# A change to a kernel

A Trainium2 kernel in raw Bass. Each change is traced through the code before it is run; then its result is given, and at the end why.

## The inputs

From the reference program:

~~~python
D_MODEL = 1024
BATCH = 1
SEQ = 1024
DEPTH = 1
DEC_BATCH = 1
DEC_SEQ = 32
PAST_LEN = 256
CHUNK = 64
N_META = 16
HEAD_DIM = 64
A_HEADS = 8
A_KV_HEADS = 2
A_GROUP = A_HEADS // A_KV_HEADS
A_WINDOW = 128
A_WIN_CHUNKS = A_WINDOW // CHUNK
B_HEADS = 8
SB_BLOCK = 128
ROPE_THETA = 10000.0
N_GROUPS = 4
EXPERTS_PER_GROUP = 8
N_EXPERTS = N_GROUPS * EXPERTS_PER_GROUP
TOP_K = 2
D_EXPERT = 512
MOE_BLOCK = 128
LN_EPS = 1e-5
NEG_INF = -1e30
ALPHA = (2 * DEPTH) ** 0.25
BETA_INIT = (8 * DEPTH) ** -0.25
A_Q = A_HEADS * HEAD_DIM
A_KV = A_KV_HEADS * HEAD_DIM
B_W = B_HEADS * HEAD_DIM
OFF_QA = 0
OFF_KA = OFF_QA + A_Q
OFF_VA = OFF_KA + A_KV
OFF_QB = OFF_VA + A_KV
OFF_KB = OFF_QB + B_W
OFF_VB = OFF_KB + B_W
OFF_GA = OFF_VB + B_W
OFF_GB = OFF_GA + D_MODEL
IN_W = OFF_GB + D_MODEL
kernel_name = 'hybrid_swa_sink_stickbreak_hmoe_stream'
~~~

The reference program's inputs, by name, type and shape:

~~~text
x_prompt: float32 [1, 1024, 1024]
x_sample: float32 [1, 32, 1024]
cache_a_k: float32 [1, 1, 128, 2, 64]
cache_a_v: float32 [1, 1, 128, 2, 64]
cache_b_k: float32 [1, 1, 256, 8, 64]
cache_b_v: float32 [1, 1, 256, 8, 64]
meta_tokens: float32 [16, 1024]
w_in: float32 [1, 1024, 4352]
attn_sinks: float32 [1, 8]
w_oa: float32 [1, 512, 1024]
w_ob: float32 [1, 512, 1024]
w_out: float32 [1, 1024, 1024]
ln1_g: float32 [1, 1024]
ln1_b: float32 [1, 1024]
w_router_group: float32 [1, 1024, 4]
b_router_group: float32 [1, 4]
w_router_expert: float32 [1, 1024, 32]
b_router_expert: float32 [1, 32]
w_gate: float32 [1, 32, 1024, 512]
w_up: float32 [1, 32, 1024, 512]
w_down: float32 [1, 32, 512, 1024]
ln2_g: float32 [1, 1024]
ln2_b: float32 [1, 1024]
~~~

## The kernel

This version passes the check below. Parts that the changes do not touch are left out, as marked.

~~~python
from contextlib import ExitStack
import concourse.bass as bass
from concourse import mybir
ALU = mybir.AluOpType
ACT = mybir.ActivationFunctionType
AX = mybir.AxisListType
F32 = mybir.dt.float32
F32R = mybir.dt.float32r
I32 = mybir.dt.int32
U32 = mybir.dt.uint32
P = 128
D = 1024
SEQ, DEC, META, PAST = 1024, 32, 16, 256
TOK = SEQ + DEC + META
LIVE = SEQ + DEC
SAM, MET = SEQ, SEQ + DEC
KD = D // P
# ... lines 18 to 22 left out
NE, NG, EPG = 32, 4, 8
DE = 512
MAXBLK = NE + 2 * LIVE // P
# ... lines 26 to 31 left out
NCH = 18
# ... lines 33 to 53 left out
NUNIT = len(UNITS)
UPP = NUNIT // PAIRS
BW = META + 3 * P
# ... lines 57 to 61 left out
def closes(n):
    return n == NUNIT or UNITS[n][2] == 0
# ... lines 64 to 73 left out
NGATE = 2 * KD
NTHIRD = 3 * NGATE
# ... lines 76 to 79 left out
GATE_OF = {n: gates_by(n) - 1 for n in range(NUNIT) if gates_by(n) > gates_by(n - 1)}
# ... lines 81 to 83 left out
NTL = NT + 1
NR = NG + NE
# ... lines 86 to 92 stand in the diff
YB = 5
HH = DE // 2
# ... lines 95 to 97 left out
K_IOTA = K_SMASK + NH * DEC
K_TOK = K_IOTA + MAXBLK + 1
K_HALF = K_TOK + NTL
K_N = K_HALF + 1
def rows_of(t):
    return P if t < NT else DEC
def build(nc, io):
    with ExitStack() as ctx:
# ... lines 106 to 108 left out
        h_rows = nc.dram_tensor("h_rows", [LIVE, D], F32, kind="Internal").ap()
        gates = nc.dram_tensor("gates", [KD, P, 2, LIVE], F32, kind="Internal").ap()
        y_rows = nc.dram_tensor("y_rows", [MAXBLK * P, D], F32, kind="Internal").ap()
        class Region:
            def __init__(self, base):
                self.at = base
            def take(self, name, shape, dt=F32):
                n = 4
                for k in shape[1:]:
                    n *= k
                t = nc.alloc_sbuf_tensor_at(name, shape, dt, offset=self.at)
                self.at += (n + 31) // 32 * 32
                assert self.at <= limit, (name, self.at, limit)
                return t
            def split(self, name, shape):
                hi = self.take(name + "_hi", shape, F32R)
                raw = nc.alloc_sbuf_tensor_at(name + "_raw", shape, F32, offset=self.at)
                return raw, hi, self.take(name + "_lo", shape, F32R)
        ps = ctx.enter_context(nc.psum_tensor("ps", [P, 8, 512], F32))
        keep = Region((nc.sbuf_base + 31) // 32 * 32)
        const = keep.take("const", [P, K_N])
        ident, ntri, nones, sup, ones, blkmask, rot = (const[:, k:k + P] for k in range(0, 7 * P, P))
# ... lines 131 to 133 left out
        iota = const[:, K_IOTA:K_IOTA + MAXBLK + 1]
        sinks = keep.take("sinks", [P, NH])
        sinks_s = keep.take("sinks_s", [P, 2])
        base = keep.at
# ... lines 138 to 183 left out
        nc_u = work - NCH * TOK * 4
# ... lines 185 to 198 left out
        r = Region(base)
        oraw, ohi, olo = r.split("wout", [P, KD, D])
# ... lines 201 to 206 stand in the diff
        ms_hi = [r.take(f"ms_hi{n}", [P, KD, P], F32R) for n in range(2)]
        ms_lo = [r.take(f"ms_lo{n}", [P, KD, P], F32R) for n in range(2)]
        xn = [r.take(f"xn{n}", [P, D]) for n in range(2)]
        hT = r.take("hT", [P, KD, P])
# ... lines 211 to 219 stand in the diff
        g2 = r.take("g2", [P, D])
        b2 = r.take("b2", [P, D])
        wr = r.take("wr", [P, KD, NR])
# ... lines 223 to 241 stand in the diff
        tile_i = r.take("tile_i", [P, NTL, 2], I32)
# ... lines 243 to 254 stand in the diff
        ydest = r.take("ydest", [P, NTL, 2], I32)
        scratch_end = r.at
# ... lines 257 to 271 left out
        yb = r.take("yb", [P, D])
        assert r.at <= work - 2 * 4096 - 64
# ... lines 274 to 280 stand in the diff
        sems = {}
        def s(name):
            if name not in sems:
                sems[name] = sem(name)
            return sems[name]
# ... lines 286 to 293 left out
        def _(sp):
            for k in range(KD):
                sp.dma_start(xraw[:, k, :], io["xT"][:, k, :]).then_inc(s(f"k_in{k}"), 16)
                if k < 2:
                    sp.dma_start(wraw[k][:], io["w_u"][CHUNKS[k]]).then_inc(s(f"w_in{k}"), 16)
            sp.dma_start(const[:], io["const"]).then_inc(s("const_in"), 16)
            sp.dma_start(cos[:], io["cos"]).then_inc(s("const_in"), 16)
            sp.dma_start(sin[:], io["sin"]).then_inc(s("const_in"), 16)
# ... lines 302 to 338 left out
            for f in range(NTHIRD - LATE):
                put_gate(f)
                c, j = f // 3, f % 3
                if j == 2 and c + 2 < NGATE:
                    sp.dma_start(graw[c % 2][:], io["w_mix"][(c + 2) // 2, c % 2]).then_inc(s(f"gate_in{c % 2}"), 16)
                if 0 <= f // 3 < (MAXBLK - NE) // 2 and f % 3 == 1:
                    g = NE + 2 * (f // 3)
                    sp.dma_start(y_rows[P * g:P * g + 2 * P, :].rearrange("(b p) d -> p b d", p=P),
                                 as_f32(xh[:, 0:1, 0:D]).to_broadcast([P, 2, D])).then_inc(s("stored"), 16)
# ... lines 348 to 355 left out
            for k in range(KD):
                sp.dma_start(oraw[:, k, :], io["w_out"][k]).then_inc(s(f"k_in{k}"), 16)
# ... lines 358 to 361 left out
                    take_gates(k + 2)
            sp.wait_ge(s("x_mm"), 3 * KD)
# ... lines 364 to 393 stand in the diff
                for n in range(3):
                    for q in range(2):
                        sp.wait_ge(s(f"w_used{n}"), 2 * b - 1 + q)
                        load_piece(e, n, q)
            for t in range(NTL):
                M = rows_of(t)
                sp.wait_ge(s("out_done"), t + 1)
                sp.dma_start(io["y"][P * t:P * t + M, :], on[t % 2][0:M, :]).then_inc(s(f"y_out{t % 2}"), 16)
# ... lines 402 to 407 left out
        def _(pe):
# ... lines 409 to 643 left out
            def s_values():
# ... lines 645 to 647 left out
                for a in range(2):
                    rows = slice(HD * a, HD * a + HD)
                    for m in range(PAIRS):
                        h = 2 * m + a
                        o = ps[rows, OUT_B, DEC * m:DEC * m + DEC]
                        for k, v in enumerate((cv_b[:, 0, HD * h:HD * h + HD], cv_b[:, 1, HD * h:HD * h + HD],
                                               vall_m[:, m, rows], vall_s[:, m, rows])):
                            at = P * (4 * a + k) + DEC * m
# ... lines 656 to 709 left out
            for i in range(KD):
                for j in range(3):
# ... lines 712 to 732 stand in the diff
                    last = pe.matmul(ps[0:M, 6, 0:NR], hT[:, k, 0:M], wr[:, k, :], start=k == 0, stop=k == KD - 1)
                last.then_inc(s("r_mm"), 1)
# ... lines 735 to 740 stand in the diff
                    later.insert(0, (seen[b], t0))
                last = pe.matmul(o, sup, chosen[:, t0:t1, :].rearrange("p t e -> p (t e)"), start=True,
                                 stop=not later, skip_group_check=True)
                for n, (x, t) in enumerate(later):
                    last = pe.matmul(o[:, NE * (t - t0):].rearrange("p (t e) -> p t e", e=NE), ones,
                                     x.rearrange("p (o e) -> p o e", o=1).to_broadcast([P, t1 - t, NE]), start=False,
                                     stop=n == len(later) - 1, skip_group_check=True)
                last.then_inc(s("r_pos"), 1)
            def fill_tokens(n0, n1):
                for n in range(n0, n1):
                    M = rows_of(n // 2)
                    pe.wait_ge(s("r_onehot"), n + 1)
                    pe.matmul(ps[:, 7, 0:NCOL], at_slot[n % RING][0:M, :], at_col[n % RING][0:M, :], start=n == 0,
                              stop=n == 2 * NTL - 1, skip_group_check=True).then_inc(s("r_filled"), 1)
            pe.wait_ge(s("m_read"), 3 * KD + 2)
            for t in range(NTL):
                M, n = rows_of(t), t % 2
                pe.wait_ge(s("ms_split"), t + 1)
                if t >= 2:
                    pe.wait_ge(s("r_added"), t - 1)
# ... lines 761 to 787 stand in the diff
                    last = pe.transpose(ps[:, 2 + k // 4, P * (k % 4):P * (k % 4) + P], xg[:, P * k:P * k + P], ident)
# ... lines 789 to 836 left out
        def _(act):
# ... lines 838 to 988 left out
            def hT_drain(t):
                M = rows_of(t)
                act.wait_ge(s("hT_tr"), t + 1)
                if t:
                    act.wait_ge(s("r_mm"), t)
                for c in range(2):
                    act.activation(hT[:, 4 * c:4 * c + 4, 0:M],
                                   ps[:, 4 + c, :].rearrange("p (k m) -> p k m", k=4)[:, :, 0:M], ACT.Copy
                                   ).then_inc(s("hT_out"), 1)
            def normalise(n, M, x):
                act.wait_ge(s("rstd"), 2 * n + 2)
                act.activation(x, x, ACT.Identity, bias=mv[n % 2][0:M, 5:6], scale=mv[n % 2][0:M, 4:5]
                               ).then_inc(s("normed"), 1)
            def route_exp(b):
                t0, t1 = BATCH[b]
                act.wait_ge(s("r_less"), b + 1)
                act.activation(gexp[:, t0:t1, :], gd[:, t0:t1, :], ACT.Exp).then_inc(s("r_exp"), 1)
                act.wait_ge(s("r_gap"), b + 1)
                act.activation(second[:, t0:t1, :], gap[:, t0:t1, :], ACT.Exp).then_inc(s("r_exp"), 1)
            act.wait_ge(s("m_out"), 3 * KD + 1)
            ms_round(0)
            for t in range(NTL):
                if t + 1 < NTL:
# ... lines 1012 to 1021 stand in the diff
                for c in range(2):
                    act.activation(yb[:, 512 * c:512 * c + 512], ps[:, 5 + c, :], ACT.Copy).then_inc(s("y_read"), 1)
                act.wait_ge(s("y_read"), 2 * done)
                act.dma_start(y_rows[bass.ds(P * (done - 1), P), :], yb[:]).then_inc(s("rows_out"), 16)
            def round_third(n, e, pieces=range(4)):
                for q in pieces:
                    if q % 2 == 0:
                        act.wait_ge(s(E_IN[n][q // 2]), E_IN_BEFORE[n][q // 2] + 16 * e + 16)
                    c = slice(PIECE * q, PIECE * q + PIECE)
                    act.activation(e_hi[n][:, c], e_raw[n][:, c], ACT.Copy).then_inc(s("d_hi" if n == 2 else "e_hi"), 1)
# ... lines 1032 to 1059 left out
            def more_blocks(e, b):
                last = act.value_load(last_blk[0:1, bass.ds(e, 1)], min_val=0, max_val=MAXBLK - 1)
                with act.If(last > b):
                    with act.Fori(b + 1, last + 1) as more:
                        drain_y(more)
                        silu(0, more)
                        round_h(0, more)
# ... lines 1067 to 1075 stand in the diff
            act.wait_ge(s("plan"), 3)
            more_blocks(0, 0)
# ... lines 1078 to 1094 left out
        def _(dve):
            steps = [0]
            def link(ins):
                steps[0] += 1
                ins.then_inc(s("dve_step"), 1)
                dve.wait_ge(s("dve_step"), steps[0])
# ... lines 1101 to 1207 left out
            def sticks(n):
# ... lines 1209 to 1212 left out
                if not opens(n):
                    dve.wait_ge(s("b_scan"), 2 * n)
                    first = BW - width(n - 1)
# ... lines 1216 to 1228 left out
                dve.tensor_tensor(wgt[n % 2][:, :, 0:W], x[:, :, BW + 1 - W:BW + 1], x[:, :, BW - W:BW],
                                  ALU.subtract).then_inc(s("b_w"), 1)
            def drain_of(n):
                p, i, lo, hi = UNITS[n]
                tile = NT * p + i
                dve.wait_ge(s("b_pv"), n + 1)
                dve.tensor_copy(U[:, C_QB + p, P * i:P * i + P], ps[:, OUT_B, 0:P]).then_inc(s("b_out"), 1)
# ... lines 1236 to 1244 left out
            for n in range(NUNIT + 1):
                sticks(n)
# ... lines 1247 to 1257 stand in the diff
                dve.wait_ge(s("mix_hi"), i + 1)
                dve.tensor_tensor(mlo[i % 2][:], mraw[i % 2][:], as_f32(mhi[i % 2][:]), ALU.subtract
# ... lines 1260 to 1266 left out
            def mix_of(i, j):
# ... lines 1268 to 1270 left out
                if q == 0:
                    dve.wait_ge(s("gate_mm"), NTHIRD)
# ... lines 1273 to 1280 left out
                dve.tensor_tensor(mT[:, i, cols], mixa[:], mixb[:], ALU.add).then_inc(s("m_out"), 1)
            for i in range(KD):
                for j in range(3):
# ... lines 1284 to 1286 left out
                    if j == 1:
                        dve.wait_ge(s("o_hi"), i + 1)
                        dve.tensor_tensor(olo[:, i, :], oraw[:, i, :], as_f32(ohi[:, i, :]), ALU.subtract
# ... lines 1290 to 1295 stand in the diff
                dve.tensor_tensor(ms_lo[n][:, :, 0:M], mT[:, :, P * t:P * t + M], as_f32(ms_hi[n][:, :, 0:M]),
                                  ALU.subtract).then_inc(s("ms_split"), 1)
            def stats(n, M, x):
# ... lines 1299 to 1304 left out
                dve.tensor_scalar(v[:, 2:3], v[:, 1:2], EPS, None, ALU.add).then_inc(s("var_out"), 1)
                dve.tensor_scalar(v[:, 3:4], v[:, 0:1], -1.0, None, ALU.mult).then_inc(s("var_out"), 1)
            def norm1(t):
                M, n = rows_of(t), t % 2
                h = hkeep[0:M, t, :]
                dve.wait_ge(s("o_mm"), t + 1)
                dve.wait_ge(s(f"xn_in{n}"), 16 * (t // 2) + 16)
                dve.scalar_tensor_tensor(out=halves(h), in0=halves(xn[n][0:M, :]), scalar=ALPHA,
                                         in1=ps[0:M, 2 * n:2 * n + 2, :], op0=ALU.mult, op1=ALU.add
# ... lines 1314 to 1325 stand in the diff
                link(dve.tensor_reduce(out, m, AX.X, ALU.max))
                return order
            def route(b):
                t0, t1 = BATCH[b]
                T, t = t1 - t0, slice(t0, t1)
                dve.wait_ge(s("r_read"), t1)
# ... lines 1332 to 1353 left out
                dve.tensor_reduce(gap[:, t, :], ed2[:, 0:T, :], AX.X, ALU.max).then_inc(s("r_gap"), 1)
                dve.wait_ge(s("r_gap"), b + 1)
                link(dve.tensor_tensor(ed2[:, 0:T, :], ed2[:, 0:T, :], gap[:, t, :].to_broadcast([P, T, EPG]),
                                       ALU.subtract))
                order = first_top(erank[:, t, 1:2], em[:, 0:T, :], ed2[:, 0:T, :], EPG, T)
# ... lines 1359 to 1367 stand in the diff
                if b:
                    link(dve.tensor_reduce(seen[b + 1][:], chosen[:, t, :].rearrange("p t e -> p e t"), AX.X, ALU.add))
                    dve.tensor_tensor(seen[b + 1][:], seen[b + 1][:], seen[b][:], ALU.add).then_inc(s("r_chosen"), 1)
# ... lines 1371 to 1377 left out
            def place(b):
                t0, t1 = BATCH[b]
                T, t = t1 - t0, slice(t0, t1)
                at = ps[:, 6, PLACES:PLACES + NE * T].rearrange("p (t o e) -> p t o e", t=T, o=1)
                dve.wait_ge(s("r_pos"), b + 1)
                dve.tensor_tensor(posx[:, 0:T], onehot[:, t], at.to_broadcast([P, T, 2, NE]), ALU.mult
                                  ).then_inc(s("r_loc"), 1)
                dve.wait_ge(s("r_loc"), b + 1)
                link(dve.tensor_reduce(loc[:, t, :], posx[:, 0:T], AX.X, ALU.add))
# ... lines 1387 to 1394 stand in the diff
                for n in range(n0, n1):
# ... lines 1396 to 1406 stand in the diff
                dve.wait_ge(s("r_exp"), 2 * b + 2)
                link(dve.tensor_reduce(gsum[:, t, :], gexp[:, t, :], AX.X, ALU.add))
                link(dve.scalar_tensor_tensor(out=eden[:, t, :], in0=second[:, t, :], scalar=1.0, in1=gsum[:, t, :],
# ... lines 1410 to 1467 stand in the diff
                        dve.wait_ge(s("d_hi"), 4 * e + (q + 1))
                    else:
                        dve.wait_ge(s("e_hi"), 8 * e + (4 * n + q + 1))
# ... lines 1471 to 1476 stand in the diff
                    dve.wait_ge(s("hb_tr"), 2 * (b - 1) + (half + 1))
# ... lines 1478 to 1480 left out
            def rest_x(b):
                for c in range(2):
                    dve.wait_ge(s("xb_hi"), 2 * b + (c + 1))
                    dve.tensor_tensor(xb_lo[:, 4 * c:4 * c + 4, :], ps[:, 2 + c, :].rearrange("p (k m) -> p k m", k=4),
                                      as_f32(xb_hi[:, 4 * c:4 * c + 4, :]), ALU.subtract
                                      ).then_inc(s("xb_split"), 1)
# ... lines 1487 to 1503 left out
            def more_blocks(e, b):
                last = dve.value_load(last_blk[0:1, bass.ds(e, 1)], min_val=0, max_val=MAXBLK - 1)
                with dve.If(last > b):
                    with dve.Fori(b + 1, last + 1) as more:
                        hidden(0, more, False)
                        rest_h(0, more)
# ... lines 1510 to 1524 stand in the diff
                b = dve.value_load(last_blk[0:1, bass.ds(e - 1, 1)], min_val=0, max_val=MAXBLK - 2) + 1
                new_expert(b, e)
# ... lines 1527 to 1533 stand in the diff
            link(dve.tensor_reduce(yfirst[:], own, AX.X, ALU.add))
            dve.tensor_tensor(ydest[:].rearrange("p t k -> p (t k)"), yfirst[:], loc[:].rearrange("p t k -> p (t k)"),
                              ALU.add).then_inc(s("ydest"), 1)
# ... lines 1537 to 1542 stand in the diff
            for t in range(NTL):
                M, n = rows_of(t), t % YB
# ... lines 1545 to 1555 left out
        def _(pool):
            pool.wait_ge(s("rope_done"), 3 * NROPE)
            pool.tensor_copy(qas_s[:], U[:, C_QA:C_QA + 4, SAM:MET]).then_inc(s("as_staged"), 1)
            for i in range(NT):
                pool.wait_ge(s("a_qhi"), i + 1)
                pool.tensor_tensor(qal[i % 2][:], U[:, C_QA:C_QA + 4, P * i:P * i + P], as_f32(qah[i % 2][:]),
                                   ALU.subtract).then_inc(s("a_qlo"), 1)
# ... lines 1563 to 1569 left out
            def rstd(n, M):
                v = mv[n % 2][0:M]
                pool.wait_ge(s("var_out"), 2 * n + 2)
                pool.tensor_tensor(v[:, 4:5], v[:, 2:3], const[0:M, K_HALF:K_HALF + 1], ALU.pow
                                   ).then_inc(s("rstd"), 1)
                pool.wait_ge(s("rstd"), 2 * n + 1)
# ... lines 1576 to 1581 stand in the diff
                h = hkeep[0:M, t, :]
                rstd(t, M)
                gain(t, h, g1[0:M, :])
                pool.wait_ge(s("gained"), t + 1)
                pool.tensor_tensor(h, h, b1[0:M, :], ALU.add).then_inc(s("h_done"), 1)
            pool.wait_ge(s("rows_out"), 16 * NTL)
            def step(count):
                pool.wait_ge(s("pool_step"), count)
                pool.tensor_tensor(tick[:], zero[0:1, :], zero[0:1, :], ALU.add).then_inc(s("pool_step"), 1)
            def fetch(b, first):
                if not first:
                    column = pool.value_load(blk_i[0:1, 1, bass.ds(b, 1)], min_val=0, max_val=NE * NTL - 1)
# ... lines 1594 to 1601 stand in the diff
                                        in_offset=bass.IndirectOffsetOnAxis(ap=idx[:, 0:1], axis=0)
                                        ).then_inc(s("x_got"), 16)
            def more_blocks(e, b):
                last = pool.value_load(last_blk[0:1, bass.ds(e, 1)], min_val=0, max_val=MAXBLK - 1)
# ... lines 1606 to 1613 stand in the diff
            with pool.Fori(1, NE) as e:
                b = pool.value_load(last_blk[0:1, bass.ds(e - 1, 1)], min_val=0, max_val=MAXBLK - 2) + 1
# ... lines 1616 to 1618 left out
            pool.wait_ge(s("rows_out"), 16 * NTL + 16 * nb)
# ... lines 1620 to 1638 left out
def constants(np):
# ... lines 1640 to 1654 left out
    const = np.concatenate([np.asarray(c, np.float32) for c in cols], axis=1)
# ... lines 1656 to 1660 left out
def lay_out(np, x):
    a = {k: np.asarray(v) for k, v in x.items()}
    const, cos, sin = constants(np)
# ... lines 1664 to 1683 left out
    for k in ("ln1_g", "ln1_b", "ln2_g", "ln2_b"):
# ... lines 1685 to 1691 stand in the diff
    moe[:, 0:2] = gu.transpose(1, 4, 3, 2, 0, 5).reshape(NE, 2, P, GC)
# ... lines 1693 to 1696 left out
def kernel(**inputs):
# ... lines 1698 to 1702 left out
    io = {k: nc.dram_tensor(k, v.shape, mybir.dt.from_np(v.dtype), kind="ExternalInput").ap()
          for k, v in arrays.items()}
    for k, shape in _OUTS.items():
        io[k] = nc.dram_tensor(k, shape, F32, kind="ExternalOutput").ap()
# ... lines 1707 to 1714 left out
    return tuple(np.ascontiguousarray(x) for x in out)
~~~

## The check

Each version is built for the chip and then run in the instruction-level simulator with its race detector on. The run must end, and the outputs must be finite and agree with the reference within bounds. A version can fail by a data race, a semaphore race, a deadlock, NaN or inf, wrong values, a read of memory that it has not written, or a refusal by the build. The simulator fills memory that was never written with NaN and refuses most reads of bytes that still belong to an earlier tile.

## Change 1, to the kernel above

~~~diff
--- before.py
+++ after.py
@@ -86,7 +86,8 @@
 GC = KD * DE
 SILU_SET = "silu_and_others"
 NCOL = NE * NTL
-BATCH = [(0, 4), (4, 7), (7, NTL)]
+BATCH = [(0, 4), (4, 6), (6, NTL)]
+TB = 4
 RING = 4
 PLACES = 64
 PIECE = GC // 4
@@ -201,6 +202,11 @@
         mixa = r.take("mixa", [P, TW])
         mixb = r.take("mixb", [P, TW])
         assert r.at <= nc_u
+        r = Region(base + 2 * 4 * KD * D)
+        lg = r.take("lg", [P, NTL, NR])
+        elm = r.take("elm", [P, TB, NG, EPG])
+        seen = [r.take(f"seen{n}", [P, NE]) for n in range(len(BATCH) + 1)]
+        assert r.at <= nc_u
         r = Region(nc_u)
         hkeep = r.take("hkeep", [P, NTL, D])
         moe_small = r.at
@@ -211,9 +217,9 @@
         g1 = r.take("g1", [P, D])
         assert r.at <= work
         tokens = r.take("tokens", [P, NCOL], I32)
+        ring_at = r.at
         at_col = [r.take(f"at_col{n}", [P, NCOL]) for n in range(RING)]
         count = r.take("count", [P, NCOL])
-        seen = [r.take(f"seen{n}", [P, NE]) for n in range(len(BATCH) + 1)]
         assert r.at <= work
         r = Region(after_m)
         b1 = r.take("b1", [P, D])
@@ -223,19 +229,21 @@
         rbias = r.take("rbias", [P, NR])
         bn = r.take("bn", [P, 2, 6])
         mv = [r.take(f"mv{n}", [P, 6]) for n in range(2)]
-        lg = r.take("lg", [P, NTL, NR])
+        gcol = r.take("gcol", [P, KD])
+        bcol = r.take("bcol", [P, KD])
+        wsum = r.take("wsum", [P, NR])
+        wbias = r.take("wbias", [P, NR])
+        shift = r.take("shift", [P, NR])
         falling = r.take("falling", [P, EPG])
-        gtop, elow, etop, e2top, gsum, eden = (r.take(n, [P, NTL, 1]) for n in ("gtop", "elow", "etop", "e2top", "gsum",
-                                                                               "eden"))
+        gtop, elow, etop, gsum, eden, gap, second = (r.take(n, [P, NTL, 1]) for n in
+                                                     ("gtop", "elow", "etop", "gsum", "eden", "gap", "second"))
         gd, gm, gsel, gexp = (r.take(n, [P, NTL, NG]) for n in ("gd", "gm", "gsel", "gexp"))
-        elm = r.take("elm", [P, 4, NG, EPG])
-        ed, em, ed2 = (r.take(n, [P, 4, EPG]) for n in ("ed", "em", "ed2"))
-        eoh = r.take("eoh", [P, 4, 2, EPG])
+        ed, em, ed2 = (r.take(n, [P, TB, EPG]) for n in ("ed", "em", "ed2"))
+        eoh = r.take("eoh", [P, TB, 2, EPG])
         erank = r.take("erank", [P, NTL, 2])
-        gap, second = (r.take(n, [P, NTL, 1]) for n in ("gap", "second"))
         onehot = r.take("onehot", [P, NTL, 2, NE])
         chosen = r.take("chosen", [P, NTL, NE])
-        posx = r.take("posx", [P, 4, 2, NE])
+        posx = r.take("posx", [P, TB, 2, NE])
         exk = r.take("exk", [P, NTL, 2])
         loc = r.take("loc", [P, NTL, 2])
         prow = r.take("prow", [P, NTL, 2])
@@ -243,12 +251,14 @@
         tile_f = r.take("tile_f", [P, NTL, 2])
         slot = r.take("slot", [P, NTL, 2])
         colx = r.take("colx", [P, NTL, 2])
+        slot_at = r.at
         at_slot = [r.take(f"at_slot{n}", [P, P]) for n in range(RING)]
         cnt_i = r.take("cnt_i", [P, NE], I32)
         nblk = r.take("nblk", [P, NE])
-        cum = [r.take("cum", [P, NE])]
+        total = r.take("total", [P, NE])
         first_row = r.take("first_row", [P, NE])
-        blk = r.take("blk", [1, 4, MAXBLK + 1])
+        reach = r.take("reach", [P, NE])
+        blk = r.take("blk", [P, 4])
         blk_i = r.take("blk_i", [1, 2, MAXBLK + 1], I32)
         last_blk = r.take("last_blk", [1, NE], I32)
         yfirst = r.take("yfirst", [P, 2 * NTL])
@@ -274,7 +284,7 @@
         idx = nc.alloc_sbuf_tensor_at("idx", [P, 1], I32, offset=scratch_end)
         tick = nc.alloc_sbuf_tensor_at("tick", [1, 1], F32, offset=scratch_end + 32)
         assert scratch_end + 64 <= limit
-        cmp = nc.alloc_sbuf_tensor_at("cmp", [P, NTL * 2 * NE * 3], F32, offset=r.at)
+        cmp = nc.alloc_sbuf_tensor_at("cmp", [P, NTL * 2 * NE], F32, offset=r.at)
         r = Region(base)
         yg = [[r.take(f"yg{n}{k}", [P, D]) for k in range(2)] for n in range(YB)]
         on = [r.take(f"on{n}", [P, D]) for n in range(2)]
@@ -364,30 +374,37 @@
             sp.wait_ge(s("m_out"), 3 * KD + 1)
             for n in range(2):
                 sp.dma_start(xn[n][:], io["x_nat"][P * n:P * n + P, :]).then_inc(s(f"xn_in{n}"), 16)
-            for dst, src in ((rbias, "b_r"), (g1, "ln1_g"), (b1, "ln1_b"), (g2, "ln2_g"), (b2, "ln2_b")):
-                sp.dma_start(dst[:], io[src].partition_broadcast(P)).then_inc(s("ln_in"), 16)
-            sp.dma_start(wr[:], io["w_r"]).then_inc(s("ln_in"), 16)
-            sp.dma_start(count[:], io["count"].partition_broadcast(P)).then_inc(s("ln_in"), 16)
-            for t in range(NTL):
-                M = rows_of(t)
-                sp.wait_ge(s("h_done"), t + 1)
-                sp.dma_start(h_rows[P * t:P * t + M, :], hkeep[0:M, t, :]).then_inc(s("rows_out"), 16)
-                if t + 2 < NTL:
-                    M2 = rows_of(t + 2)
-                    sp.dma_start(xn[t % 2][0:M2, :], io["x_nat"][P * (t + 2):P * (t + 2) + M2, :]
-                                 ).then_inc(s(f"xn_in{t % 2}"), 16)
+            for dst, src in ((g1, "ln1_g"), (b1, "ln1_b")):
+                sp.dma_start(dst[:], io[src].partition_broadcast(P)).then_inc(s("ln1_in"), 16)
+            sp.dma_start(wr[:], io["w_r"]).then_inc(s("wr_in"), 16)
+            sp.dma_start(rbias[:], io["b_r"].partition_broadcast(P)).then_inc(s("wr_in"), 16)
+            for dst, src in ((g2, "ln2_g"), (b2, "ln2_b")):
+                sp.dma_start(dst[:], io[src].partition_broadcast(P)).then_inc(s("ln2_in"), 16)
             def load_piece(e, n, q):
                 c = slice(2 * PIECE * q, 2 * PIECE * q + 2 * PIECE)
                 src = io["w_moe"][bass.ds(e, 1), n, :, c].rearrange("a p c -> (a p) c")
                 sp.dma_start(e_raw[n][:, c], src).then_inc(s(E_IN[n][q]), 16)
+            def put_rows(t):
+                M = rows_of(t)
+                sp.wait_ge(s("h_done"), t + 1)
+                sp.dma_start(h_rows[P * t:P * t + M, :], hkeep[0:M, t, :]).then_inc(s("rows_out"), 16)
+            for t in range(NTL - 2):
+                M = rows_of(t + 2)
+                sp.wait_ge(s("r_added"), t + 1)
+                sp.dma_start(xn[t % 2][0:M, :], io["x_nat"][P * (t + 2):P * (t + 2) + M, :]).then_inc(s(f"xn_in{t % 2}"), 16)
+                if t:
+                    put_rows(t - 1)
             sp.wait_ge(s("ms_hi"), NTL)
             sp.wait_ge(s("ms_split"), NTL)
             for q in range(2):
                 load_piece(0, 2, q)
+            put_rows(NTL - 3)
             sp.wait_ge(s("o_mm"), NTL)
             for n in range(2):
                 for q in range(2):
                     load_piece(0, n, q)
+            put_rows(NTL - 2)
+            put_rows(NTL - 1)
             sp.wait_ge(s("plan"), 3)
             with sp.Fori(1, NE) as e:
                 b = sp.value_load(last_blk[0:1, bass.ds(e - 1, 1)], min_val=0, max_val=MAXBLK - 2) + 1
@@ -712,21 +729,33 @@
                     mix_third(i, j)
             def turn_rows(t):
                 M = rows_of(t)
-                pe.wait_ge(s("h_done"), t + 1)
+                pe.wait_ge(s("r_added"), t + 1)
                 if t:
                     pe.wait_ge(s("hT_out"), 2 * t)
                 for k in range(KD):
                     last = pe.transpose(ps[:, 4 + k // 4, P * (k % 4):P * (k % 4) + M],
                                         hkeep[0:M, t, P * k:P * k + P], ident[0:M, 0:M])
                 last.then_inc(s("hT_tr"), 1)
+            def turn_gains():
+                pe.wait_ge(s("ln1_in"), 16 * 2)
+                for n, g in enumerate((g1, b1)):
+                    for k in range(KD):
+                        last = pe.transpose(ps[:, 6 + n, k:k + 1], g[0:1, P * k:P * k + P], ident[0:1, 0:1])
+                last.then_inc(s("gain_tr"), 1)
+            def route_sums():
+                pe.wait_ge(s("wr_gain"), 2)
+                for n, w in enumerate((wr, at_col[0][:].rearrange("p (k c) -> p k c", k=KD))):
+                    for k in range(KD):
+                        last = pe.matmul(ps[:, 6 + n, 0:NR], ones, w[:, k, :], start=k == 0, stop=k == KD - 1)
+                last.then_inc(s("wr_sum"), 1)
             def route_logits(t):
                 M = rows_of(t)
                 pe.wait_ge(s("hT_out"), 2 * t + 2)
                 if t == 0:
-                    pe.wait_ge(s("ln_in"), 16 * 7)
+                    pe.wait_ge(s("wr_read"), 2)
                 if t:
                     pe.wait_ge(s("r_read"), t)
-                done = sum(t >= t1 for _, t1 in BATCH)
+                done = (t >= 5) + (t >= 7)
                 if done:
                     pe.wait_ge(s("r_loc"), done)
                 for k in range(KD):
@@ -735,6 +764,7 @@
             def route_places(b):
                 t0, t1 = BATCH[b]
                 o = ps[:, 6, PLACES:PLACES + NE * (t1 - t0)]
+                pe.wait_ge(s("r_read"), t1 + 1 if b < 2 else t1)
                 pe.wait_ge(s("r_chosen"), b + 1)
                 later = [(chosen[:, t, :], t + 1) for t in range(t0, t1 - 1)]
                 if b:
@@ -761,27 +791,36 @@
                 for k in range(KD):
                     if t == 0:
                         pe.wait_ge(s("o_split"), k + 1)
-                    elif k == 3 and t in (6, 7):
-                        fill_tokens(4 * (t - 6), 4 * (t - 5))
-                    elif k == 4 and t in (5, 8):
-                        route_places((t - 5) // 3)
-                    elif k == 7:
+                    elif k == 0 and t == 1:
+                        turn_gains()
+                    elif k == 1 and t == 8:
+                        fill_tokens(4, 8)
+                    elif k == 2:
                         turn_rows(t - 1)
+                    elif k == 3 and t == 7:
+                        fill_tokens(0, 4)
+                    elif k == 4 and t == 1:
+                        route_sums()
+                    elif k == 4 and t in (6, 8):
+                        route_places((t - 6) // 2)
+                    elif k == 6:
+                        route_logits(t - 1)
                     for c in range(2):
                         o, cols = ps[0:M, 2 * n + c, :], slice(512 * c, 512 * c + 512)
                         pe.matmul(o, ms_hi[n][:, k, 0:M], ohi[:, k, cols], start=k == 0, stop=False)
                         pe.matmul(o, ms_hi[n][:, k, 0:M], olo[:, k, cols], start=False, stop=False)
                         last = pe.matmul(o, ms_lo[n][:, k, 0:M], ohi[:, k, cols], start=False, stop=k == KD - 1)
                 last.then_inc(s("o_mm"), 1)
-                if t:
-                    route_logits(t - 1)
+            turn_rows(NTL - 1)
             fill_tokens(8, 12)
-            turn_rows(NTL - 1)
-            fill_tokens(12, 14)
             route_logits(NTL - 1)
             route_places(2)
             pe.matmul(ps[:, 0, 0:NE], ones, seen[3][:], start=True, stop=True).then_inc(s("r_count"), 1)
-            fill_tokens(14, 18)
+            fill_tokens(12, 18)
+            pe.wait_ge(s("blk_done"), 1)
+            for n in range(2):
+                last = pe.transpose(ps[0:1, 1, P * n:P * n + P], blk[:, 2 * n:2 * n + 1], ident)
+            last.then_inc(s("blk_tr"), 1)
             def turn_x(b):
                 pe.wait_ge(s("x_got"), 16 * b + 16)
                 for k in range(KD):
@@ -1012,10 +1051,9 @@
                     ms_round(t + 1)
                 if t:
                     hT_drain(t - 1)
-                normalise(t, rows_of(t), hkeep[0:rows_of(t), t, :])
-                if t in (5, 8):
-                    route_exp((t - 5) // 3)
-            hT_drain(NTL - 1)
+                    normalise(t - 1, rows_of(t - 1), hkeep[0:rows_of(t - 1), t - 1, :])
+                if t in (6, 8):
+                    route_exp((t - 6) // 2)
             def drain_y(done):
                 act.wait_ge(s("w_used2"), 2 * done)
                 act.wait_ge(s("rows_out"), 16 * (NTL - 1) + 16 * done)
@@ -1067,9 +1105,13 @@
                         silu(1, more)
                         round_x(more + 1)
                         round_h(1, more)
-            for n in (2, 0, 1):
-                round_third(n, 0)
+            round_third(2, 0)
+            hT_drain(NTL - 1)
+            normalise(NTL - 1, rows_of(NTL - 1), hkeep[0:rows_of(NTL - 1), NTL - 1, :])
+            round_third(0, 0)
+            round_third(1, 0, range(2))
             route_exp(2)
+            round_third(1, 0, range(2, 4))
             act.preload_act_table_set(SILU_SET)
             round_x(0)
             new_expert(0, 0, True)
@@ -1247,11 +1289,11 @@
                 if n == 0:
                     gate_rest(0)
                     gate_rest(1)
+                if n >= 2 and closes(n - 2):
+                    drain_of(n - 2)
                 if n % UPP == UPP - 2 and n < NUNIT - UPP:
                     stage_rest(n // UPP + 1)
-                if n >= 2 and closes(n - 2):
-                    drain_of(n - 2)
-                if n in GATE_OF and GATE_OF[n] % 3 == 1 and 3 < GATE_OF[n] < NTHIRD - 3:
+                if n in GATE_OF and GATE_OF[n] % 3 == 2 and GATE_OF[n] > 3:
                     gate_rest(GATE_OF[n] // 3 + 1)
             drain_of(NUNIT - 1)
             def mix_rest(i):
@@ -1290,6 +1332,12 @@
                                           ).then_inc(s("o_split"), 1)
             dve.wait_ge(s("m_out"), 3 * KD + 1)
             link(dve.memset(lg[:], 0.0))
+            for k in range(EPG):
+                last = dve.memset(falling[:, k:k + 1], float(EPG - k))
+            link(last)
+            for k in range(0, NCOL, 48):
+                last = dve.tensor_scalar(count[:, k:k + 48], iota[:, 0:48], float(k), None, ALU.add)
+            link(last)
             def ms_rest(t):
                 M, n = rows_of(t), t % 2
                 dve.wait_ge(s("ms_hi"), t + 1)
@@ -1314,12 +1362,30 @@
                                          ).then_inc(s("r_added"), 1)
                 dve.wait_ge(s("r_added"), t + 1)
                 stats(t, M, h)
+            def gain_routes():
+                dve.wait_ge(s("wr_in"), 16 * 2)
+                dve.wait_ge(s("gain_tr"), 1)
+                for n, c in enumerate((gcol, bcol)):
+                    last = dve.tensor_copy(c[:], ps[:, 6 + n, 0:KD])
+                link(last)
+                for x, c, n in ((at_col[0][:].rearrange("p (k c) -> p k c", k=KD), bcol, 1), (wr, gcol, 2)):
+                    dve.tensor_tensor(x[:], wr[:], c[:].rearrange("p (k o) -> p k o", o=1).to_broadcast([P, KD, NR]),
+                                      ALU.mult).then_inc(s("wr_gain"), 1)
+                    dve.wait_ge(s("wr_gain"), n)
+            def take_sums():
+                dve.wait_ge(s("wr_sum"), 1)
+                dve.tensor_copy(wsum[:], ps[:, 6, 0:NR]).then_inc(s("wr_read"), 1)
+                dve.tensor_tensor(wbias[:], ps[:, 7, 0:NR], rbias[:], ALU.add).then_inc(s("wr_read"), 1)
+                dve.wait_ge(s("wr_read"), 2)
             def take_logits(t):
                 M = rows_of(t)
+                v = mv[t % 2][0:M]
+                dve.wait_ge(s("rstd"), 2 * t + 2)
+                link(dve.scalar_tensor_tensor(out=shift[0:M, :], in0=wsum[0:M, :], scalar=v[:, 5:6], in1=wbias[0:M, :],
+                                              op0=ALU.mult, op1=ALU.add))
                 dve.wait_ge(s("r_mm"), t + 1)
-                dve.tensor_tensor(lg[0:M, t, :], ps[0:M, 6, 0:NR], rbias[0:M, :], ALU.add).then_inc(s("r_read"), 1)
-            def spread(x, shape):
-                return x.to_broadcast(shape)
+                dve.scalar_tensor_tensor(out=lg[0:M, t, :], in0=ps[0:M, 6, 0:NR], scalar=v[:, 4:5], in1=shift[0:M, :],
+                                         op0=ALU.mult, op1=ALU.add).then_inc(s("r_read"), 1)
             def first_top(out, m, diff, n, T):
                 order = falling[:, EPG - n:EPG].rearrange("p (o c) -> p o c", o=1).to_broadcast([P, T, n])
                 link(dve.scalar_tensor_tensor(out=m, in0=diff, scalar=0.0, in1=order, op0=ALU.is_equal, op1=ALU.mult))
@@ -1359,9 +1425,10 @@
                 link(dve.tensor_tensor(eoh[:, 0:T, 1, :], order, erank[:, t, 1:2].to_broadcast([P, T, EPG]),
                                        ALU.is_equal))
                 for k in range(2):
-                    link(dve.tensor_tensor(
+                    last = dve.tensor_tensor(
                         onehot[:, t, k, :].rearrange("p t (g e) -> p t g e", g=NG), mine,
-                        eoh[:, 0:T, k, :].rearrange("p t (o e) -> p t o e", o=1).to_broadcast([P, T, NG, EPG]), ALU.mult))
+                        eoh[:, 0:T, k, :].rearrange("p t (o e) -> p t o e", o=1).to_broadcast([P, T, NG, EPG]), ALU.mult)
+                link(last)
                 dve.tensor_tensor(chosen[:, t, :], onehot[:, t, 0, :], onehot[:, t, 1, :], ALU.add
                                   ).then_inc(s("r_all"), 1)
                 dve.wait_ge(s("r_all"), b + 1)
@@ -1387,8 +1454,8 @@
                 link(dve.tensor_copy(tile_i[:, t, :], loc[:, t, :]))
                 link(dve.tensor_scalar(tile_i[:, t, :], tile_i[:, t, :], 7, None, ALU.arith_shift_right))
                 link(dve.tensor_copy(tile_f[:, t, :], tile_i[:, t, :]))
-                link(dve.scalar_tensor_tensor(out=slot[:, t, :], in0=tile_f[:, t, :], scalar=-float(P), in1=loc[:, t, :],
-                                              op0=ALU.mult, op1=ALU.add))
+                dve.scalar_tensor_tensor(out=slot[:, t, :], in0=tile_f[:, t, :], scalar=-float(P), in1=loc[:, t, :],
+                                         op0=ALU.mult, op1=ALU.add)
                 link(dve.scalar_tensor_tensor(out=colx[:, t, :], in0=exk[:, t, :], scalar=float(NTL),
                                               in1=tile_f[:, t, :], op0=ALU.mult, op1=ALU.add))
             def mark(n0, n1):
@@ -1396,11 +1463,12 @@
                     t, k, M = n // 2, n % 2, rows_of(n // 2)
                     if n >= RING:
                         dve.wait_ge(s("r_filled"), n - RING + 1)
-                    dve.tensor_scalar(at_slot[n % RING][0:M, :], count[0:M, 0:P], slot[0:M, t, k:k + 1], None,
-                                      ALU.is_equal)
-                    dve.tensor_scalar(at_col[n % RING][0:M, :], count[0:M, :], colx[0:M, t, k:k + 1],
-                                      const[0:M, K_TOK + t:K_TOK + t + 1], ALU.is_equal, ALU.mult
-                                      ).then_inc(s("r_onehot"), 1)
+                    dve.tensor_tensor(at_slot[n % RING][0:M, :], count[0:M, 0:P],
+                                      slot[0:M, t, k:k + 1].to_broadcast([M, P]), ALU.is_equal)
+                    dve.scalar_tensor_tensor(out=at_col[n % RING][0:M, :], in0=count[0:M, :],
+                                             scalar=colx[0:M, t, k:k + 1],
+                                             in1=const[0:M, K_TOK + t:K_TOK + t + 1].to_broadcast([M, NCOL]),
+                                             op0=ALU.is_equal, op1=ALU.mult).then_inc(s("r_onehot"), 1)
             def weights(b):
                 t0, t1 = BATCH[b]
                 t = slice(t0, t1)
@@ -1410,58 +1478,6 @@
                                               op0=ALU.add, op1=ALU.mult))
                 link(dve.reciprocal(prow[:, t, 0:1], eden[:, t, :]))
                 link(dve.tensor_tensor(prow[:, t, 1:2], prow[:, t, 0:1], second[:, t, :], ALU.mult))
-            ms_rest(0)
-            for t in range(NTL):
-                if t + 1 < NTL:
-                    ms_rest(t + 1)
-                if t == 0:
-                    dve.wait_ge(s("ln_in"), 16 * 7)
-                    for k in range(EPG):
-                        last = dve.memset(falling[:, k:k + 1], float(EPG - k))
-                    link(last)
-                if t in (5, 8):
-                    place((t - 5) // 3)
-                norm1(t)
-                if t:
-                    take_logits(t - 1)
-                if t in (4, 7):
-                    route((t - 4) // 3)
-                if t in (5, 8):
-                    mark(*((0, 4) if t == 5 else (8, 14)))
-                    weights((t - 5) // 3)
-                if t == 6:
-                    mark(4, 8)
-            take_logits(NTL - 1)
-            route(2)
-            place(2)
-            mark(14, 18)
-            dve.wait_ge(s("r_count"), 1)
-            link(dve.tensor_scalar(cnt_i[:], ps[:, 0, 0:NE], float(P - 1), None, ALU.add))
-            link(dve.tensor_scalar(cnt_i[:], cnt_i[:], 7, None, ALU.arith_shift_right))
-            link(dve.tensor_copy(nblk[:], cnt_i[:]))
-            link(dve.tensor_scalar(nblk[:], nblk[:], 1.0, None, ALU.max))
-            total = cum[0]
-            link(dve.tensor_tensor_scan(total[:], ones[:, 0:NE], nblk[:], 0.0, ALU.mult, ALU.add))
-            dve.wait_ge(s("r_filled"), 2 * NTL)
-            dve.tensor_copy(tokens[:], ps[:, 7, 0:NCOL]).then_inc(s("tokens"), 1)
-            dve.tensor_scalar(last_blk[:], total[0:1, :], -1.0, None, ALU.add).then_inc(s("plan"), 1)
-            NB1 = MAXBLK + 1
-            cells = cmp[0:1, 0:NB1 * NE].rearrange("p (b e) -> p b e", e=NE)
-            link(dve.tensor_tensor(cells, total[0:1, :].rearrange("p (o e) -> p o e", o=1).to_broadcast([1, NB1, NE]),
-                                   iota[0:1, :].rearrange("p (b o) -> p b o", o=1).to_broadcast([1, NB1, NE]),
-                                   ALU.is_le))
-            link(dve.tensor_reduce(blk[:, 0, :], cells, AX.X, ALU.add))
-            link(dve.tensor_tensor(cells, cells,
-                                   nblk[0:1, :].rearrange("p (o e) -> p o e", o=1).to_broadcast([1, NB1, NE]),
-                                   ALU.mult))
-            link(dve.tensor_reduce(blk[:, 1, :], cells, AX.X, ALU.add))
-            link(dve.tensor_scalar(blk[:, 0, :], blk[:, 0, :], float(NE - 1), None, ALU.min))
-            link(dve.tensor_tensor(blk[:, 2, :], iota[0:1, :], blk[:, 1, :], ALU.subtract))
-            link(dve.scalar_tensor_tensor(out=blk[:, 3, :], in0=blk[:, 0, :], scalar=float(NTL),
-                                          in1=blk[:, 2, :], op0=ALU.mult, op1=ALU.add))
-            dve.tensor_copy(blk_i[:, 0, :], blk[:, 0, :]).then_inc(s("plan"), 1)
-            dve.tensor_scalar(blk_i[:, 1, :], blk[:, 3, :], float(NE * NTL - 1), None, ALU.min
-                              ).then_inc(s("plan"), 1)
             def rest_third(n, e, pieces=range(4)):
                 for q in pieces:
                     if n == 2:
@@ -1471,6 +1487,60 @@
                     c = slice(PIECE * q, PIECE * q + PIECE)
                     dve.tensor_tensor(e_lo[n][:, c], e_raw[n][:, c], as_f32(e_hi[n][:, c]), ALU.subtract
                                       ).then_inc(s("d_split" if n == 2 else "e_split"), 1)
+            ms_rest(0)
+            for t in range(NTL):
+                if t + 1 < NTL:
+                    ms_rest(t + 1)
+                if t == 1:
+                    take_sums()
+                if t == 6:
+                    place(0)
+                    mark(0, 4)
+                if t == 7:
+                    mark(4, 8)
+                if t == 8:
+                    place(1)
+                    mark(8, 12)
+                norm1(t)
+                if t == 0:
+                    gain_routes()
+                if t:
+                    take_logits(t - 1)
+                if t in (4, 6):
+                    route((t - 4) // 2)
+                if t == 7:
+                    weights(0)
+            dve.wait_ge(s("rstd"), 2 * NTL)
+            rest_third(2, 0, range(2))
+            take_logits(NTL - 1)
+            route(2)
+            place(2)
+            mark(12, 18)
+            dve.wait_ge(s("r_filled"), 2 * NTL)
+            dve.tensor_copy(idx[:, 0:1], ps[:, 7, 0:1]).then_inc(s("idx_set"), 1)
+            dve.tensor_copy(tokens[:], ps[:, 7, 0:NCOL]).then_inc(s("tokens"), 1)
+            dve.wait_ge(s("r_count"), 1)
+            link(dve.tensor_scalar(cnt_i[:], ps[:, 0, 0:NE], float(P - 1), None, ALU.add))
+            link(dve.tensor_scalar(cnt_i[:], cnt_i[:], 7, None, ALU.arith_shift_right))
+            link(dve.tensor_copy(nblk[:], cnt_i[:]))
+            link(dve.tensor_scalar(nblk[:], nblk[:], 1.0, None, ALU.max))
+            link(dve.tensor_tensor_scan(total[:], ones[:, 0:NE], nblk[:], 0.0, ALU.mult, ALU.add))
+            dve.tensor_scalar(last_blk[:], total[0:1, :], -1.0, None, ALU.add).then_inc(s("plan"), 1)
+            here = const[:, K_TOK:K_TOK + 1]
+            link(dve.tensor_tensor(reach[:], total[:], here.to_broadcast([P, NE]), ALU.is_le))
+            link(dve.tensor_reduce(blk[:, 0:1], reach[:], AX.X, ALU.add))
+            link(dve.tensor_tensor(reach[:], reach[:], nblk[:], ALU.mult))
+            link(dve.tensor_reduce(blk[:, 1:2], reach[:], AX.X, ALU.add))
+            link(dve.tensor_scalar(blk[:, 0:1], blk[:, 0:1], float(NE - 1), None, ALU.min))
+            link(dve.tensor_tensor(blk[:, 3:4], here, blk[:, 1:2], ALU.subtract))
+            dve.scalar_tensor_tensor(out=blk[:, 2:3], in0=blk[:, 0:1], scalar=float(NTL), in1=blk[:, 3:4], op0=ALU.mult,
+                                     op1=ALU.add).then_inc(s("blk_done"), 1)
+            rest_third(0, 0, range(2))
+            dve.wait_ge(s("blk_tr"), 1)
+            dve.tensor_copy(blk_i[:, 0, :], ps[0:1, 1, 0:MAXBLK + 1]).then_inc(s("plan"), 1)
+            dve.tensor_scalar(blk_i[:, 1, :], ps[0:1, 1, P:P + MAXBLK + 1], float(NE * NTL - 1), None, ALU.min
+                              ).then_inc(s("plan"), 1)
+            rest_third(0, 0, range(2, 4))
             def hidden(half, b, first):
                 dve.wait_ge(s("silu"), 2 * b + (half + 1))
                 if not first:
@@ -1510,15 +1580,15 @@
                         hidden(1, more, False)
                         rest_x(more + 1)
                         rest_h(1, more)
-            rest_third(2, 0)
-            rest_third(0, 0)
+            rest_x(0)
             rest_third(1, 0)
-            rest_x(0)
+            rest_third(2, 0, range(2, 4))
             hidden(0, 0, True)
             rest_h(0, 0)
             hidden(1, 0, True)
             rest_x(1)
             rest_h(1, 0)
+            weights(1)
             weights(2)
             more_blocks(0, 0)
             with dve.Fori(1, NE) as e:
@@ -1527,7 +1597,7 @@
                 more_blocks(e, b)
             link(dve.tensor_tensor(first_row[:], total[:], nblk[:], ALU.subtract))
             link(dve.tensor_scalar(first_row[:], first_row[:], float(P), None, ALU.mult))
-            own = cmp[:, 0:NTL * 2 * NE].rearrange("p (a e) -> p a e", e=NE)
+            own = cmp[:].rearrange("p (a e) -> p a e", e=NE)
             link(dve.tensor_tensor(own, onehot[:].rearrange("p t k e -> p (t k) e"),
                                    first_row[:].rearrange("p (o e) -> p o e", o=1).to_broadcast([P, 2 * NTL, NE]),
                                    ALU.mult))
@@ -1537,6 +1607,8 @@
             def shift2(t):
                 M, n = rows_of(t), t % 2
                 dve.wait_ge(s("gained"), NTL + t + 1)
+                if t == 0:
+                    dve.wait_ge(s("ln2_in"), 16 * 2)
                 if t >= 2:
                     dve.wait_ge(s(f"y_out{n}"), 16 * (t // 2))
                 dve.tensor_tensor(on[n][0:M, :], yg[t % YB][0][0:M, :], b2[0:M, :], ALU.add).then_inc(s("out_done"), 1)
@@ -1576,6 +1648,8 @@
                 pool.tensor_tensor(v[:, 5:6], v[:, 3:4], v[:, 4:5], ALU.mult).then_inc(s("rstd"), 1)
             def gain(n, x, g):
                 pool.wait_ge(s("normed"), n + 1)
+                if n in (0, NTL):
+                    pool.wait_ge(s("ln2_in" if n else "ln1_in"), 16 * 2)
                 pool.tensor_tensor(x, x, g, ALU.mult).then_inc(s("gained"), 1)
             for t in range(NTL):
                 M = rows_of(t)
@@ -1594,8 +1668,7 @@
                     pool.wait_ge(s("x_got"), 16 * b)
                     pool.wait_ge(s("xb_tr"), b)
                     step(2 * b)
-                pool.tensor_copy(idx[:], tokens[:, 0:1] if first else tokens[:, bass.ds(column, 1)]
-                                 ).then_inc(s("idx_set"), 1)
+                    pool.tensor_copy(idx[:], tokens[:, bass.ds(column, 1)]).then_inc(s("idx_set"), 1)
                 pool.wait_ge(s("idx_set"), b + 1)
                 step(2 * b + 1)
                 pool.indirect_dma_start(out=xg[:], out_offset=None, in_=h_rows,
@@ -1606,8 +1679,8 @@
                 with pool.If(last > b):
                     with pool.Fori(b + 1, last + 1) as more:
                         fetch(more + 1, False)
+            fetch(0, True)
             pool.wait_ge(s("tokens"), 1)
-            fetch(0, True)
             pool.wait_ge(s("plan"), 3)
             fetch(1, False)
             more_blocks(0, 0)
@@ -1685,7 +1758,6 @@
         d[k] = a[k][0]
     d["w_r"] = np.concatenate([a["w_router_group"][0], a["w_router_expert"][0]], axis=1
                               ).reshape(KD, P, NR).transpose(1, 0, 2)
-    d["count"] = np.arange(NCOL, dtype=np.float32)
     d["b_r"] = np.concatenate([a["b_router_group"][0], a["b_router_expert"][0]])
     gu = np.stack([a["w_gate"][0], a["w_up"][0]]).reshape(2, NE, KD, P, 2, HH)
     moe = np.empty((NE, 3, P, GC), np.float32)
~~~

### Trace

1. Hunks in order.
- BATCH becomes (0,4),(4,6),(6,9), with TB=4.
- `lg`, `elm`, `seen` move to `base + 2*4*KD*D`. Names `ring_at` and `slot_at` appear.
- New tiles are `gcol`, `bcol`, `wsum`, `wbias`, `shift`, `total`, `reach` and `blk` [P,4]. `cmp` shrinks.
- SP: semaphore `ln_in` splits into `ln1_in`, `wr_in`, `ln2_in`. The `count` load goes, row stores are delayed, and `xn` reloads wait on `r_added`.
- PE: rows are transposed before normalising. `turn_gains` and `route_sums` use banks 6 and 7. Places and fills move. `blk` is transposed into bank 1.
- ACT: `normalise` lags by one tile, and rounding interleaves with the tail.
- DVE: the `gate_rest` condition changes. `count` is made from `iota`, the gain is folded into `wr`, links are dropped, the plan is computed on partitions, `idx` is written from bank 7, and `weights` moves.
- Pool: `gain` waits on the new semaphores, and `fetch(0, True)` precedes the `tokens` wait. `lay_out` drops `count`.

2. Space. wout is split into hi and lo, each KD*D*4 = 32768 bytes, so the new region starts just past `olo`. It holds 9*36*4=1296, 512 and 4*128 bytes. The mix buffers there are dead once `m_out` reaches 3*KD+1, and DVE waits on that before `memset(lg)`. Lines that could hold later owners of those bytes are left out. PE issues the `seen[3]` count matmul before `fill_tokens(12, 18)`, and the Trainium skill (TensorE) states that matmuls complete in program order, so `seen` is free once `r_filled` reaches 18.

3. Gate condition: `GATE_OF[n] % 3 == 2 and GATE_OF[n] > 3`, with NTHIRD=48 and NGATE=16. G=5 gives chunk 2, G=8 gives 3, G=44 gives 15. Before, G=4 gave 2 and G=43 gave 15, and 46 would give 16. Now only G=47 would give 16. `GATE_OF` covers `range(NUNIT)` with `gates_by(n) - 1`, so 47 appears only if all 48 gates are counted by unit NUNIT-1. `gates_by` and `gate_rest` are left out, so this stays open. The lead over PE also shrinks by one third: gate 6 needs chunk 2, split at the unit of gate 5. PE's placement is unseen too.

4. The first trips of the tile loop. PE t=0 gives `o_mm`=1. DVE does ms_rest(0), ms_rest(1), norm1(0), then `gain_routes` waits `gain_tr`. PE t=1 needs `ms_split` 2, already given, and `turn_gains` runs at k=0. `turn_rows(0)` at k=2 needs `r_added` 1, given. `route_sums` at k=4 needs `wr_gain` 2, given by gain_routes. DVE t=1 does ms_rest(2), for which ACT's ms_round(2) stands ahead of hT_drain(0), then `take_sums`. PE k=6 `route_logits(0)` waits `wr_read` 2. No cycle appears.

5. Does the fold compute the right logits? v5 is -mean*rstd and v4 is rstd. The result is rstd*(h·(w g)) + v5*sum(w g) + sum(w b) + bias. The first `wr_gain` product fills `at_col[0]` from the unscaled `wr` and is waited on before `wr` is overwritten. NCOL=288=8*36 fits the view. `ones` is P by P, so sums land on all partitions. Banks 6 and 7 are rewritten only after `wr_gain` 2, which follows the linked gcol/bcol copies. Each DVE instruction has one PSUM input. The algebra holds.

6. In-place normalisation against PE's read of `hkeep`. ACT runs `hT_drain(t - 1)`, waiting `hT_tr >= t`, before `normalise(t - 1)`. The last tile has the same order after `round_third(2, 0)`. Pool's gain waits `normed`. `shift` is linked before `lg` is written. mv[(t-1)%2] is not touched by stats(t). stats(t+1) follows on DVE; its guard against ACT is left out. A wait for normed(t-1) there would be met in ACT's iteration t.

7. Bank 6. At PE t=6 k=4, route_places(0) waits `r_read` 5, so logits 0 to 4 are read; logits 4 was the last issued. Then route_logits(5) waits `r_loc` 1. At t=8, places(1) waits `r_read` 7 and logits(7) waits `r_loc` 2. Places(2) waits `r_read` 9. Widths are 128, 64 and 96 from column 64. Neither a collision nor a cleared live group is found.

8. The ring of four. mark(0,4) at DVE t=6 needs places(0), from PE t=6. PE t=7 fills 0-3, and DVE t=7 mark(4,8) waits `r_filled` 1..4. PE t=8 k=1 fills 4-7, and k=4 gives places(1) for DVE's place(1). mark(8,12) waits 5..8. mark(12,18) at n=17 waits 14, and PE's interleaved fill 13 supplies it. Tiles 4 and 5 are n=8..11, matching batch 1.

9. Tail. DVE waits `rstd` 18. Pool reaches rstd(8) after normed 8, from ACT t=8, which needs hT_tr 8 from PE k=2. `rest_third(2, 0, range(2))` needs d_hi 2. SP's loads stand behind put_rows(5) only, so ACT proceeds. ACT's hT_drain(8) needs `turn_rows(NTL - 1)`, which precedes fill(8,12). E_IN 0 and 1 need put_rows(6) and o_mm 9, both reachable. route_exp(2) follows loads that do not wait on it. `h_done` 9 comes after normalise(8). weights(1) waits r_exp 4, given at ACT t=8.

10. Dropped links. `slot` has no increment, but `colx` after it is linked. The onehot pair is likewise closed by `link(last)`. The Trainium skill describes the VectorE queue as strict FIFO, and the second instruction's completion is waited on. The two writes are disjoint.

11. The plan. Partition p stands for block p, because `K_TOK` column 0 multiplies the hit into a token index for tile 0. MAXBLK=48 and 49 columns are copied from the [1,128] transposes. Column 0 is the expert and column 2 is expert*9+local, as before. PE waits `blk_done` before writing bank 1. Could later expert matmuls enter bank 1 during DVE's copy? Their lines are left out; DVE's `rest_x(0)` comes after that copy, so an `xb_split` wait would order them. `count` uses iota[:,0:48] six times, giving 0..287.

12. `idx` comes from bank 7 after `r_filled` 18. Pool waits `idx_set` 1 and `rows_out` 16*NTL. `tokens` is waited on before fetch(1). ln2 waits stand in `gain` for n=NTL and in `shift2`. `e2top` and `spread` have no printed reader left.

13. Forecast. No fault follows from printed lines. The riskiest new access is PE's read of `hkeep` before ACT rewrites it, closed by `hT_drain(t - 1)` ahead of `normalise(t - 1)`. The leading doubt is gate_rest(16), or the reduced split lead, which would hang; bank 1 comes next. A pass is the likelier result.

Verdict before the run: it passes the check (chance of passing: 71 in 100).

### Result

The version failed with a data race.

~~~text
RaceCondition: Single-core race (core 0)
WRITE(shift_164) without proper synchronization with prior op READ(shift_164) which is DVE instruction #959, but this WRITE is only synchronized with DVE instructions through #958.
Prior Instruction I-10630 : DVE TensorScalarPtr wait:S[r_mm]>=8 out=[dt.float32@lg_131_set+252:[[324, 128], [1, 36]]] in=[dt.float32@ps_set+3072:[[4096, 128], [1, 36]], dt.float32@mv1_159_set+4:[[6, 128], [1, 1]], dt.float32@shift_164_set:[[36, 128], [1, 36]]] op0=AluOpType.mult reverse0=False op1=AluOpType.add reverse1=False apply_transpose=False is_tensor_scalar_addr=False is_scalar_tensor_tensor=True is_tensor_tensor_scan=False negate_second_output=False  update:S[r_read]++1
Current Instruction I-10637 : DVE TensorScalarPtr wait:S[rstd]>=18 out=[dt.float32@shift_164_set:[[36, 32], [1, 36]]] in=[dt.float32@wsum_162_set:[[36, 32], [1, 36]], dt.float32@mv0_158_set+5:[[6, 32], [1, 1]], dt.float32@wbias_163_set:[[36, 32], [1, 36]]] op0=AluOpType.mult reverse0=False op1=AluOpType.add reverse1=False apply_transpose=False is_tensor_scalar_addr=False is_scalar_tensor_tensor=True is_tensor_tensor_scan=False negate_second_output=False  update:S[dve_step]++1
~~~

## Trying a fix

The message names a write after read on `shift`. The prior operation, DVE #959, waits `r_mm` >= 8 and uses `mv1`: it is the `lg` write of `take_logits(7)`. The current one waits `rstd` >= 18, uses `mv0` and covers 32 partitions: it writes `shift` in `take_logits(8)`. The change made `shift` one shared tile, linked into its reader, with nothing from that reader to the next writer. For tiles 1 to 7, `norm1` stands between and waits `r_added` on a later DVE instruction. Before tile 8 stand only the `rstd` wait and `rest_third(2, 0, range(2))`, which waits on ACT's `d_hi`; synchronization stops at #958. A repair that keeps the one shared `shift` tile must supply completion of the previous read. `r_read` already counts it, so a wait inside `take_logits` covers every tile. No second printed place shows this slip.

~~~diff
--- before.py
+++ after.py
@@ -1381,4 +1381,6 @@
                 M = rows_of(t)
                 v = mv[t % 2][0:M]
+                if t:
+                    dve.wait_ge(s("r_read"), t)
                 dve.wait_ge(s("rstd"), 2 * t + 2)
                 link(dve.scalar_tensor_tensor(out=shift[0:M, :], in0=wsum[0:M, :], scalar=v[:, 5:6], in1=wbias[0:M, :],
~~~

Before tile t writes `shift`, exactly t logits reads have incremented `r_read`, so the wait covers the last reader, can always be met, and precedes increment t + 1. It adds no bytes and no cycle, since those increments come from earlier DVE instructions. The remaining risk is a second fault in the tail: early `e_lo` writes over left-out addresses, bank 1 reuse, or the split order. The printed order of these looks sound, so a pass is likelier. Chance of passing: 77 in 100.

The patched version passed the check.

The run confirms that completion of the previous `shift` read was the missing order; it does not show that a chip would have failed, and the patched version was not run on a chip. The wait cures the fault. For tiles 1 to 7 the `r_added` wait already gave that order, so one wait for `r_read` at `NTL - 1` before `take_logits(NTL - 1)` would also serve. Only the tile 8 `shift` write loses freedom to overlap the preceding read.

## Why change 1 failed

The rule comes from the message: DVE queue order alone does not order a read before a later write. Before the change there was no `shift`; each call wrote its own slice of `lg` from PSUM and `rbias`. The Trainium skill (PSUM page) calls the VectorE queue strict FIFO, and its VectorE page measures a stale read-after-write, which is another hazard. With two subtracts between, likely only the checker objects (not run).

The trace in hindsight. Step 6 stopped short: "`shift` is linked before `lg` is written". That is true and covers the write before its own read. The reverse pair, the read and the next call's write, was never tested, so the link was taken to protect the buffer.

Step 9 walked the very stretch, but looked only for deadlock. Listing each wait between calls 7 and 8 (`rstd`, `d_hi`) finds none that follows the read. Step 13 is therefore false where it says that no fault follows from printed lines: `take_logits`, its calls and the waits between the last two are all printed.

Step 9 also says SP's loads stand behind `put_rows(5)` only. They stand as well behind the `r_added` waits and the waits for `ms_hi` and `ms_split` at `NTL`, all reachable. Step 3's doubt about `gate_rest(16)` and step 11's about bank 1 are not faults: the patched version keeps both pieces of code and passes.

To carry over. When a change adds a single scratch tile that a helper writes and reads on every call, check the last read against the next call's write. Do it for the call after the loop too, where the waits that stood between calls may be missing.
